# Hybrid decoder layer: attention, state-space branch, gated mixing and feed-forward

A Trainium2 kernel in raw Bass, and a series of changes to it. Each change is traced through the code, then its result is given.

The weights stream from DRAM as 329 chunks of `[P, 2048]`. ScalarE copies each half chunk into `whi` as float32r, VectorE subtracts that copy to form `wlo`, and TensorE accumulates products of high and low parts in four rotating PSUM tensors, `main`. VectorE drains those tensors and counts each drain in `bank_free`, which lets TensorE reuse a bank, while `pe_halves` counts the half chunks that TensorE has consumed. The attention steps and the state-space steps are interleaved with the projection chunks and use the remaining PSUM tensors `X01`, `X2` and `X3`. Each engine runs its own program with `Fori` loops, and only explicit semaphore waits order one engine against another.

## The inputs

The reference program's inputs, by name, type and shape:

~~~text
x: float32 [1, 256, 2048]
meta_tokens: float32 [16, 2048]
rel_bias: float32 [32, 32]
ln_in_g: float32 [2048]
ln_in_b: float32 [2048]
w_in: float32 [1, 2048, 17472]
b_in: float32 [1, 17472]
conv_w: float32 [1, 4, 6144]
conv_b: float32 [1, 6144]
dt_bias: float32 [1, 64]
a_log: float32 [1, 64]
d_skip: float32 [1, 64]
ssd_norm_w: float32 [1, 4096]
attn_sinks: float32 [1, 32]
w_attn_br: float32 [1, 2048, 2048]
w_ssd_br: float32 [1, 4096, 2048]
w_out: float32 [1, 2048, 2048]
ln1_g: float32 [1, 2048]
ln1_b: float32 [1, 2048]
w_up: float32 [1, 2048, 8192]
w_down: float32 [1, 8192, 2048]
ln2_g: float32 [1, 2048]
ln2_b: float32 [1, 2048]
~~~

## The kernel

This version passes the check below. Parts that the changes do not touch are left out, as marked.

~~~python
from contextlib import ExitStack
import numpy as np
import concourse.bass as bass
from concourse import mybir
F32 = mybir.dt.float32
F32R = mybir.dt.float32r
ALU = mybir.AluOpType
ACT = mybir.ActivationFunctionType
AXX = mybir.AxisListType.X
P = 128
D = 2048
SEQ = 256
META = 16
NTOK = META + SEQ
KT = D // P
HEADS, KVH, HD = 32, 8, 64
DIN = 4096
GROUPS = 8
EPG = 8
SH = 64
DFF = 8192
UT = 32
EPS = 1e-5
ALPHA = 2.0 ** 0.25
TAB = 416
NEG = -1e30
C_V, C_DT, C_K, C_QG, C_F1, C_PA, C_SSD, C_F2, C_PB, C_WO = 0, 4, 5, 9, 41, 47, 63, 143, 153, 185
C_UP = (201, 265)
C_DN = (233, 297)
CHUNKS = 329
T_V, T_DT, T_K, T_QG, T_F1, T_PA, T_SSD, T_F2, T_PB, T_WO = 0, 3, 4, 8, 40, 46, 62, 126, 136, 152
T_UP = (160, 200)
T_DN = (192, 232)
O_LNG, O_LNB, O_L1G, O_L1B, O_BQ, O_BK, O_BG, O_BX, O_CB, O_CW, O_NW = 0, 16, 32, 48, 64, 80, 84, 116, 164, 212, 404
NCOL = 436
R_SINK, R_BDT, R_DTB, R_ALOG, R_DSK = 0, 32, 96, 160, 224
NROW = 288
def build(nc, w, x, meta, consts, onehot, relb, cols, rows, bv, bz, lnrows, out):
    table = nc.dram_tensor("rel_table", (P, HEADS, TAB), F32, kind="Internal").ap()
    gates = nc.dram_tensor("gate_rows", (32, P, SEQ), F32, kind="Internal").ap()
    mixa = nc.dram_tensor("mix_a_rows", (16, P, SEQ), F32, kind="Internal").ap()
    base = -(-nc.sbuf_base // 128) * 128
    def place(name, shape, dt, at):
        size = 4 * int(np.prod(shape[1:]))
        assert base + at + size <= nc.sbuf_top, name
        return nc.alloc_sbuf_tensor_at(name, shape, dt, offset=base + at)
# ... lines 47 to 49 left out
    H = place("H", [P, KT, 2, NTOK], F32R, 65536)
    U = place("U", [P, UT, 2, SEQ], F32R, 100352)
# ... lines 52 to 66 left out
    F = at + 10368
# ... lines 68 to 74 left out
    V = place("V", [P, 3, 512], F32, F)
    K = place("K", [P, 4, NTOK], F32, F + 6144)
# ... lines 77 to 80 left out
    S = place("S", [P, 2, TAB], F32, F + 21824)
# ... lines 82 to 93 left out
    R = place("R", [P, EPG, P], F32, F + 21920)
    M = place("M", [P, EPG, P], F32, F + 26016)
# ... lines 96 to 109 left out
    with ctx:
        main = [ctx.enter_context(nc.psum_tensor(f"main{i}", [P, 512], F32)) for i in range(4)]
        X01 = ctx.enter_context(nc.psum_tensor("X01", [P, 1024], F32))
        X2 = ctx.enter_context(nc.psum_tensor("X2", [P, 512], F32))
        X3 = ctx.enter_context(nc.psum_tensor("X3", [P, 512], F32))
        def sem(name):
            return ctx.enter_context(nc.semaphore(name))
# ... lines 117 to 213 left out
            def load(s, slot):
                sp.wait_ge(lo_ready, 2 * s - 6)
                sp.dma_start(raw[:, slot, :], w[s]).then_inc(chunk_loaded[slot], 16)
# ... lines 217 to 220 left out
                def part(q0, q1, c0, key0, n, shift):
                    src = bass.AP(table.tensor, 2 * hp * TAB + q0 * (HEADS * TAB - 1) + shift + key0,
                                  [[HEADS * TAB - 1, q1 - q0], [TAB, 2], [1, n]])
                    sp.dma_start(b[q0:q1, :, c0:c0 + n], src).then_inc(bias_loaded[buf], 16)
# ... lines 225 to 248 left out
        def _(pe):
            def hi(h, a, b):
                return whi[:, h % 4, a:b]
            def lo(h, a, b):
                return wlo[:, h % 4, a:b]
            def feature_tile(s, cm4, bank, moving, moving_hi, k0=0, kn=KT, first=True, last=True, narrow=None):
                for h in range(2):
                    pe.wait_ge(lo_ready, 2 * s + h + 1)
                    for i in range(8):
                        k = 8 * h + i
                        a, b = i * P, (i + 1) * P
                        start, stop = first and k == 0, last and k == 15
                        if narrow is None:
                            pe.matmul(bank[:, :], hi(2 * cm4 + h, a, b), moving(k0 + k), start=start, stop=False)
                            m = pe.matmul(bank[:, 0:SEQ], lo(2 * cm4 + h, a, b), moving_hi(k0 + k),
                                          start=False, stop=stop)
                        else:
                            n = bank[:, 0:NTOK]
                            pe.matmul(n, hi(2 * cm4 + h, a, b), narrow(k, 0), start=start, stop=False)
                            pe.matmul(n, hi(2 * cm4 + h, a, b), narrow(k, 1), start=False, stop=False)
                            m = pe.matmul(n, lo(2 * cm4 + h, a, b), narrow(k, 0), start=False, stop=stop)
                    m.then_inc(pe_halves, 1)
            def token_chunk(s, cm4, banks, tokens, c, nchunks):
                for h in range(2):
                    pe.wait_ge(lo_ready, 2 * s + h + 1)
                    for i in range(2):
# ... lines 275 to 277 left out
                        for bank, tok in zip(banks, tokens):
# ... lines 279 to 281 left out
                            m = pe.matmul(o, tokens_of(k, 0, tok), lo(2 * cm4 + h, a, b), start=False, stop=stop)
                    m.then_inc(pe_halves, 1)
            def tokens_of(k, part, tok):
                if source[0] == "H":
                    return H[:, k, part, 0:META] if tok == 0 else H[:, k, part, META + (tok - 1) * P:META + tok * P]
                return U[:, k, part, (tok - 1) * P:tok * P]
# ... lines 288 to 295 left out
            for k in range(KT):
# ... lines 297 to 300 left out
                pe.transpose(bank[:, META:META + P], xt[:, 1, k * P:(k + 1) * P], ident)
                pe.transpose(bank[:, META + P:NTOK], xt[:, 2, k * P:(k + 1) * P], ident).then_inc(ln_turn, 1)
            pe.wait_ge(tab_loaded, 32)
            pe.matmul(X01[0:32, 0:TAB], rb[:, :], oh[:, :], start=True, stop=True).then_inc(tab_mm, 1)
# ... lines 305 to 309 left out
            for tok in range(3):
                o = main[3][0:META, 0:SH] if tok == 0 else main[3][:, tok * SH:(tok + 1) * SH]
                for k in range(KT):
# ... lines 313 to 315 left out
                    m = pe.matmul(o, tokens_of(k, 0, tok), lo(0, a, a + SH), start=False, stop=k == KT - 1)
            m.then_inc(pe_halves, 2)
            for c in range(4):
                pe.wait_ge(bank_free, T_K + c - 3)
                feature_tile(C_K + c, (C_K + c) % 4, main[(T_K + c) % 4], None, None, narrow=h_nar)
                if c == 3:
# ... lines 322 to 327 left out
                    pe.matmul(X2[:, 4 * SH:5 * SH], ones, dta[:, 1, :], start=True, stop=True).then_inc(dt_mm, 1)
            def scores(n, par, hp2):
                pe.wait_ge(bank_free, T_QG - 1 + 2 * hp2)
                pe.wait_ge(kv_cur, kv_count[0])
                if not (isinstance(n, int) and n == 0):
# ... lines 333 to 350 left out
            def head_out(n, b, kvc):
# ... lines 352 to 355 left out
                if par == 0 and not (isinstance(n, int) and n == 0):
                    pe.wait_ge(at_oh, n // 2 if isinstance(n, int) else half(n))
                    pe.wait_ge(at_ol, n // 2 if isinstance(n, int) else half(n))
                p0 = 64 * par
                v = lambda seg, rows_: vcur[0:rows_, seg, p0:p0 + 64]
# ... lines 361 to 380 left out
            def half(n):
                return nonlocal_half[0]
            def qg_steps(it, steps_of):
                for c in range(8):
                    pe.wait_ge(bank_free, 8 * it + T_QG + c - 3)
                    feature_tile(8 * it + C_QG + c, (C_QG + c) % 4, main[(T_QG + c) % 4], h_all, h_hi)
                    attention(it, c, steps_of)
            qg_steps(0, lambda c: c >= 0)
            with pe.Fori(1, 4) as it:
                qg_steps(it, lambda c: True)
            for c in range(6):
                pe.wait_ge(bank_free, T_F1 + c - 3)
                feature_tile(C_F1 + c, (C_F1 + c) % 4, main[(T_F1 + c) % 4], h_all, h_hi)
                attention(4, c, lambda c: c < 0)
            pe.wait_ge(at_oh, 16)
            pe.wait_ge(at_ol, 16)
            with pe.Fori(0, 4) as it:
                for c in range(4):
                    pe.wait_ge(bank_free, 4 * it + T_PA + c - 3)
                    feature_tile(4 * it + C_PA + c, (C_PA + c) % 4, main[(T_PA + c) % 4], u_all, u_high, k0=16)
            def turn_x(n_turn, n_act, src, cols_=3):
                pe.wait_ge(x_act, n_act)
                pe.wait_ge(x_tok, n_turn - 1)
                pe.transpose(X3[0:META, 0:P], src[:, 0:META], ident)
                m = pe.transpose(X3[:, P:2 * P], src[:, META:META + P], ident)
                if cols_ == 3:
                    m = pe.transpose(X3[:, 2 * P:3 * P], src[:, META + P:NTOK], ident)
                m.then_inc(x_turn, 1)
            def ssd_side(g, c, prev, par):
                q = None if prev is None else prev
                if c == 0 and prev is not None:
                    turn_x(5 * prev + 5, 6 * prev + 6, post[:, 1, :])
                if c == 1 and prev is not None:
                    pe.wait_ge(x_tok, 5 * prev + 5)
                    for t in range(2):
                        m = pe.matmul(X3[:, t * P:(t + 1) * P], bc[:, 0, META + t * P:META + (t + 1) * P],
                                      bc[:, 1, META + t * P:META + (t + 1) * P], start=True, stop=True)
                    m.then_inc(s_cb, 1)
                    pe.wait_ge(s_r, 2 * prev + 1)
                    if not isinstance(prev, int) or prev > 0:
                        pe.wait_ge(s_gh, 4 * prev)
                        pe.wait_ge(s_gl, 4 * prev)
                    for i in range(2):
                        m = pe.matmul(X01[:, i * 512:(i + 1) * 512], tri_after, R[:, 4 * i:4 * i + 4, :],
                                      start=True, stop=True)
                    m.then_inc(s_seg, 1)
                    pe.wait_ge(s_xs, 2 * prev + 1)
                    pe.matmul(X2[:, :], btok[0:META, 0, :], xs[0:META, :], start=True, stop=True).then_inc(s_stm, 1)
                if c == 2 and prev is not None:
                    pe.wait_ge(s_exp, 2 * prev + 1)
                    pe.wait_ge(s_r, 2 * prev + 2)
                    for i in range(2):
                        m = pe.matmul(X01[:, i * 512:(i + 1) * 512], tri_after, R[:, 4 * i:4 * i + 4, :],
                                      start=True, stop=True)
                    m.then_inc(s_seg, 1)
                    pe.wait_ge(s_xs, 2 * prev + 2)
                    pe.wait_ge(s_st, 3 * prev + 1)
# ... lines 438 to 467 left out
                    m.then_inc(s_gt, 1)
                if c >= 7 and g is not None:
                    turn_x(5 * g + c - 5, 6 * g + c - 4, post[:, (c - 7) % 2, :])
            def ssd_steps(g, prev):
                t0 = T_SSD + 8 * g
                for c in range(10):
                    s = C_SSD + 10 * g + c
                    cm4 = (C_SSD + 10 * gpar[0] + c) % 4
                    if c < 4:
                        if c == 0:
                            pe.wait_ge(bank_free, t0 - 2)
                        token_chunk(s, cm4, (main[T_SSD % 4], main[(T_SSD + 1) % 4]), (1, 2), c, 4)
                    else:
                        pe.wait_ge(bank_free, t0 + c - 2 - 3)
                        feature_tile(s, cm4, main[(T_SSD + c - 2) % 4], None, None, narrow=h_nar)
                    ssd_side(g, c, prev, 0)
            gpar = [0]
            ssd_steps(0, None)
            with pe.Fori(0, 3) as it:
                for i in range(2):
                    gpar[0] = 1 + i
                    ssd_steps(2 * it + 1 + i, 2 * it + i)
            gpar[0] = 7
            ssd_steps(7, 6)
            for c in range(10):
                pe.wait_ge(bank_free, T_F2 + c - 3)
                feature_tile(C_F2 + c, (C_F2 + c) % 4, main[(T_F2 + c) % 4], h_all, h_hi)
                ssd_side(None, c, 7, 1)
            pe.wait_ge(s_gh, 32)
            pe.wait_ge(s_gl, 32)
            with pe.Fori(0, 4) as it:
                for c in range(8):
                    if c % 2 == 0:
                        pe.wait_ge(bank_free, 4 * it + T_PB + c // 2 - 3)
                    feature_tile(8 * it + C_PB + c, (C_PB + c) % 4, main[(T_PB + c // 2) % 4], u_all, u_high,
                                 k0=16 * (c % 2), first=c % 2 == 0, last=c % 2 == 1)
            pe.wait_ge(mx_lo, 16)
            with pe.Fori(0, 2) as it:
                for c in range(8):
                    sb = c // 4
                    if c % 4 == 0:
                        pe.wait_ge(bank_free, 4 * it + T_WO + 2 * sb - 2)
                    token_chunk(8 * it + C_WO + c, (C_WO + c) % 4,
# ... lines 511 to 520 left out
            for f in range(2):
                if f == 1:
                    pe.wait_ge(pe_halves, 2 * C_UP[1])
                with pe.Fori(0, 8) as it:
                    for c in range(4):
# ... lines 526 to 535 left out
                                    (main[(T_DN[f] + 2 * sb) % 4], main[(T_DN[f] + 2 * sb + 1) % 4]), (1, 2),
                                    c % 8, 8)
                source[0] = "H"
        @block.scalar
        def _(act):
            def split_hi(s, cm4, count):
                for h in range(2):
                    if h == 0:
                        act.wait_ge(chunk_loaded[cm4], 16 * count)
                    if not (isinstance(s, int) and s < 2):
                        act.wait_ge(pe_halves, 2 * s + h - 3)
                    act.activation(whi[:, (2 * cm4 + h) % 4, :], raw[:, cm4, h * 1024:(h + 1) * 1024],
                                   ACT.Copy).then_inc(hi_ready, 1)
            def split_static(s):
                split_hi(s, s % 4, s // 4 + 1)
            def take_lo_side(s, t, bank, buf, bias_col=None):
                act.wait_ge(pe_halves, 2 * s + 2)
                if isinstance(t, int) and t < T_QG + 2:
                    pass
                else:
                    act.wait_ge(tmp_user[0], tmp_user[1])
                if bias_col is None:
                    i = act.activation(tmp[:, buf, :], bank[:, SEQ:512], ACT.Copy)
                else:
                    i = act.activation(tmp[:, buf, :], bank[:, SEQ:512], ACT.Identity, bias=bias_col)
                i.then_inc(half_out, 1)
            tmp_user = [None, None]
            act.dma_start(cm[:, :, :], consts).then_inc(const_loaded, 16)
            act.dma_start(col[:, :], cols).then_inc(const_loaded, 16)
            act.dma_start(row[:, :], rows.partition_broadcast(P)).then_inc(const_loaded, 16)
            act.dma_start(oh[:, :], onehot).then_inc(tab_loaded, 16)
            act.dma_start(rb[:, :], relb).then_inc(tab_loaded, 16)
            act.dma_start(bvr[:, :], bv.partition_broadcast(P)).then_inc(bv_loaded, 16)
            split_static(0)
            act.wait_ge(const_loaded, 48)
            for k in range(KT):
                act.wait_ge(ln_turn, k + 1)
                if k >= 2:
                    act.wait_ge(ln_lo, k - 1)
                act.activation(lt[:, k % 2, :], main[k % 4][:, 0:NTOK], ACT.Identity, bias=col[:, O_LNB + k:O_LNB + k + 1],
                               scale=col[:, O_LNG + k:O_LNG + k + 1]).then_inc(ln_aff, 1)
            act.wait_ge(tab_mm, 1)
            act.activation(tt[:, :], X01[0:32, 0:TAB], ACT.Copy).then_inc(tab_sb, 1)
            act.wait_ge(tab_sb, 1)
            act.dma_start(table.rearrange("q h n -> h q n"),
# ... lines 581 to 587 left out
            def attention(it, c, steps_of):
# ... lines 589 to 594 left out
                if steps_of(c - 2):
# ... lines 596 to 602 left out
                    act.activation(m[:, 6:8], m[:, 2:4], ACT.Exp,
                                   bias=row[:, bass.ds(R_SINK + n, 1)]).then_inc(at_exp, 1)
                if steps_of(c - 4):
                    n, b = 8 * it + c - 4, (c - 4) % 2
                    act.wait_ge(at_pt, n + 1)
                    if not (isinstance(n, int) and n < 2):
                        act.wait_ge(at_o, n - 1)
                    act.activation(ptb[:, b, :], X01[:, 512:896], ACT.Copy).then_inc(at_big, 1)
                if steps_of(c - 5) and (c - 5) % 2 == 1:
                    hp = 4 * it + (c - 6) // 2
                    act.wait_ge(at_o, 2 * hp + 2)
                    act.activation(U[:, bass.ds(hp + 16, 1), 0, :], X3[:, 0:SEQ].unsqueeze(1), ACT.Copy).then_inc(at_oh, 1)
            def qg_steps(it, first, steps_of):
                for c in range(8):
                    s, t = 8 * it + C_QG + c, 8 * it + T_QG + c
                    split_hi(s + 1, (C_QG + c + 1) % 4, 2 * it + (C_QG + c + 1) // 4 + 1)
                    if c % 2 == 0 and not (first and c == 0):
                        gp = 4 * it + c // 2 - 1
                        act.wait_ge(bank_free, 8 * it + T_QG + c)
                        act.dma_start(gates[gp], tmp[:, 1, :]).then_inc(g_stored[1], 16)
                    attention(it, c, steps_of)
                    i = c // 2
                    if c % 2 == 0:
                        tmp_user[:] = [bank_free, 8 * it + T_QG + 2 * i - 1]
                        take = not (first and c == 0)
                        b = col[:, bass.ds(O_BQ + 4 * it + i, 1)]
                    else:
                        tmp_user[:] = [g_stored[1], 16 * (4 * it + i)]
                        take = not (first and c == 1)
                        b = col[:, bass.ds(O_BG + 4 * it + i, 1)]
                    act.wait_ge(pe_halves, 2 * s + 2)
                    if take:
                        act.wait_ge(tmp_user[0], tmp_user[1])
                    act.activation(tmp[:, c % 2, :], main[(T_QG + c) % 4][:, SEQ:512], ACT.Identity,
                                   bias=b).then_inc(half_out, 1)
            qg_steps(0, True, lambda c: c >= 0)
            with act.Fori(1, 4) as it:
                qg_steps(it, False, lambda c: True)
            def store_gate(gp, buf):
                act.wait_ge(bank_free, (T_F1 + gp - 16 if gp < 22 else T_F2 + gp - 22) + 1)
                act.dma_start(gates[gp], tmp[:, buf, :]).then_inc(g_stored[buf], 16)
            for c in range(6):
                s = C_F1 + c
                split_static(s + 1)
                store_gate(15 + c, (1 + c) % 2)
                attention(4, c, lambda c: c < 0)
                act.wait_ge(pe_halves, 2 * s + 2)
                if c % 2 == 0:
                    if c > 0:
# ... lines 652 to 654 left out
                act.activation(tmp[:, c % 2, :], main[(T_F1 + c) % 4][:, SEQ:512], ACT.Identity,
                               bias=col[:, O_BG + 16 + c:O_BG + 17 + c]).then_inc(half_out, 1)
            def pa_steps(it, first):
                for c in range(4):
# ... lines 659 to 665 left out
                    else:
                        act.wait_ge(mix_ready, j)
                        act.dma_start(mixa[j - 1], tmp[:, (c + 1) % 2, :]).then_inc(mix_stored[(c + 1) % 2], 16)
                    act.dma_start(gin[:, c % 2, :], gates[j]).then_inc(gin_loaded[c % 2], 16)
                    act.wait_ge(gin_loaded[c % 2], 32 * it + 16 * (c // 2) + 16)
                    act.activation(gin[:, c % 2, :], gin[:, c % 2, :], ACT.Sigmoid).then_inc(gin_sig, 1)
                    act.wait_ge(pe_halves, 2 * s + 2)
                    if not (first and c < 2):
                        act.wait_ge(mix_stored[c % 2], 16 * (2 * it + c // 2))
                    act.activation(tmp[:, c % 2, :], main[(T_PA + c) % 4][:, SEQ:512], ACT.Copy).then_inc(half_out, 1)
            pa_steps(0, True)
            with act.Fori(1, 4) as it:
                pa_steps(it, False)
            def silu_tile(n, i):
                act.wait_ge(x_conv, 5 * n + 5)
                v = bc[:, i, :] if i < 2 else post[:, i % 2, :]
                act.activation(v, v, ACT.Silu).then_inc(x_act, 1)
            def copy_turned(n, i):
                act.wait_ge(x_turn, n + 1)
                if i == 0:
                    act.activation(btok[0:META, 0, :], X3[0:META, 0:P], ACT.Copy)
# ... lines 687 to 691 left out
            def ssd_side(g, c, prev, zb):
                if prev is not None:
                    if c == 0:
                        silu_tile(6 * prev + 5, 5)
                        copy_turned(5 * prev + 3, 3)
                    if c == 1:
                        copy_turned(5 * prev + 4, 4)
                    if c == 2:
                        act.wait_ge(s_seg, 2 * prev + 1)
                        act.activation(M[:, :, :], X01[:, :], ACT.Exp).then_inc(s_exp, 1)
                    if c == 3:
                        act.wait_ge(s_seg, 2 * prev + 2)
                        act.activation(R[:, :, :], X01[:, :], ACT.Exp).then_inc(s_exp, 1)
                if g is not None and c == 4:
                    act.wait_ge(bank_free, 8 * g + T_SSD + 2)
                    act.activation(z[:, zb, :, :], z[:, zb, :, :], ACT.Silu).then_inc(z_act, 1)
                if prev is not None and c in (5, 6):
                    t = c - 5
                    act.wait_ge(s_g, 4 * prev + 2 * t + 2)
                    if t == 1:
                        act.wait_ge(s_ss, 2 * prev + 1)
                    act.activation(xs[:, :], y[:, t, :], ACT.Square, scale=512.0 ** -0.5,
                                   accum_out=tiny[:, t:t + 1]).then_inc(s_ss, 1)
                if g is not None and c >= 5:
                    silu_tile(6 * g + c - 5, c - 5)
                if g is not None and c in (6, 8, 9):
                    i = max(0, c - 7)
                    copy_turned(5 * g + i, i)
                if prev is not None and c in (8, 9):
                    for j in (2 * c - 16, 2 * c - 15):
                        act.wait_ge(s_gt, 2 * prev + 2)
                        act.activation(U[:, bass.ds(4 * prev + j, 1), 0, :],
                                       X01[:, j * SEQ:(j + 1) * SEQ].unsqueeze(1), ACT.Copy,
                                       scale=col[:, bass.ds(O_NW + 4 * prev + j, 1)]).then_inc(s_gh, 1)
            def ssd_steps(g, prev, gp, it2, first=False):
                for c in range(10):
                    s = C_SSD + 10 * g + c
                    n = C_SSD + 10 * gp + c + 1
                    split_hi(s + 1, n % 4, 5 * it2 + n // 4 + 1)
                    if first and c == 0:
                        act.wait_ge(mix_ready, 16)
                        act.dma_start(mixa[15], tmp[:, 1, :]).then_inc(mix_stored[1], 16)
                        act.wait_ge(mix_stored[0], 128)
                        act.wait_ge(mix_stored[1], 128)
                    if c == 1:
                        if first:
                            act.wait_ge(mix_ready, 16)
                        else:
                            act.wait_ge(bank_free, 8 * g + T_SSD - 6)
                        act.dma_start(bzr[:, :], bz[bass.ds(g, 1), :].rearrange("a n -> (a n)").partition_broadcast(P)
                                      ).then_inc(bz_loaded, 16)
                    ssd_side(g, c, prev, (gp % 2))
# ... lines 744 to 807 left out
            for f in range(2):
                def up_steps(it, first):
                    for c in range(4):
# ... lines 811 to 816 left out
                        act.activation(tmp[:, c % 2, :], main[(T_UP[f] + c) % 4][:, SEQ:512],
                                       ACT.Copy).then_inc(half_out, 1)
                        act.wait_ge(u_f, j + 1)
                        act.activation(U[:, bass.ds(4 * it + c, 1), 0, :], tmp[:, c % 2, :].unsqueeze(1),
                                       ACT.Copy).then_inc(u_hi, 1)
                if f == 0:
                    up_steps(0, True)
# ... lines 824 to 843 left out
        def _(ve):
            def split_lo(s, cm4):
                for h in range(2):
                    ve.wait_ge(hi_ready, 2 * s + h + 1)
                    ve.tensor_tensor(wlo[:, (2 * cm4 + h) % 4, :], raw[:, cm4, h * 1024:(h + 1) * 1024],
                                     whi[:, (2 * cm4 + h) % 4, :].bitcast(F32), ALU.subtract).then_inc(lo_ready, 1)
# ... lines 850 to 873 left out
            for s in range(0, C_QG):
                split_lo(s + 1, (s + 1) % 4)
                if s == 3:
                    ve.wait_ge(pe_halves, 8)
                    ve.wait_ge(bv_loaded, 16)
                    for i in range(3):
                        n = n_of[i]
                        ve.tensor_tensor(V[0:n, i, :], main[i][0:n, :], bvr[0:n, :], ALU.add).then_inc(bank_free, 1)
                if s == C_DT:
                    ve.wait_ge(pe_halves, 2 * C_DT + 2)
                    dt_chain = [0]
                    def link(i):
                        dt_chain[0] += 1
                        i.then_inc(dt_raw, 1)
                        ve.wait_ge(dt_raw, dt_chain[0])
# ... lines 889 to 917 left out
                if s >= C_K:
                    m = s - C_K
                    ve.wait_ge(pe_halves, 2 * s + 2)
                    ve.tensor_scalar(K[:, m, :], main[(T_K + m) % 4][:, 0:NTOK], col[:, O_BK + m:O_BK + m + 1], None,
                                     ALU.add).then_inc(bank_free, 1)
            def attention(it, c, steps_of):
                if steps_of(c - 2):
                    n, b = 8 * it + c - 2, (c - 2) % 2
                    hb = ((c - 2) // 2) % 2
                    m = smx[:, b, :]
                    ve.wait_ge(at_s, n + 1)
                    ve.wait_ge(bias_loaded[hb], 96 * (2 * it + ((c - 2) // 4) + 1))
                    if not (isinstance(n, int) and n < 2):
                        ve.wait_ge(at_pt, n - 1)
                    ve.scalar_tensor_tensor(out=S[:, b, :], in0=X01[:, 0:TAB], scalar=HD ** -0.5,
                                            in1=bias[:, hb, b, :], op0=ALU.mult, op1=ALU.add).then_inc(at_sb, 1)
                    ve.wait_ge(at_sb, n + 1)
                    ve.tensor_reduce(m[:, 0:1], S[:, b, 0:144], AXX, ALU.max).then_inc(at_mx, 1)
                    ve.tensor_reduce(m[:, 1:2], S[:, b, 144:TAB], AXX, ALU.max).then_inc(at_mx, 1)
                    ve.wait_ge(at_mx, 2 * n + 2)
                    ve.tensor_scalar(m[:, 2:4], m[:, 0:2], row[:, bass.ds(R_SINK + n, 1)], -1.0, ALU.max,
                                     ALU.mult).then_inc(at_neg, 1)
                    if pend[0] is not None:
                        pend[0]()
                    ve.wait_ge(at_exp, 3 * n + 3)
                    ve.tensor_tensor(m[:, 8:10], m[:, 4:6], m[:, 6:8], ALU.add).then_inc(at_den, 1)
                    ve.wait_ge(at_den, 2 * n + 1)
                    ve.reciprocal(m[:, 10:12], m[:, 8:10]).then_inc(at_den, 1)
                if steps_of(c - 4):
                    n, b = 8 * it + c - 4, (c - 4) % 2
                    ve.wait_ge(at_pt, n + 1)
                    ve.tensor_copy(ptm[:, b, :], X2[0:META, 0:SEQ]).then_inc(at_met, 1)
                if steps_of(c - 5) and (c - 5) % 2 == 1:
                    hp = 4 * it + (c - 6) // 2
                    ve.wait_ge(at_oh, hp + 1)
                    u = U[:, bass.ds(hp + 16, 1), :, :]
                    ve.tensor_tensor(u[:, :, 1, :], X3[:, 0:SEQ].unsqueeze(1), u[:, :, 0, :].bitcast(F32),
                                     ALU.subtract).then_inc(at_ol, 1)
            pend = [None]
            def add_sides(t, bank, buf, done):
                ve.wait_ge(half_out, hcount(t))
                ve.tensor_tensor(tmp[:, buf, :] if done is not q_ready else qcur[:, qb[0], :], bank[:, 0:SEQ],
                                 tmp[:, buf, :], ALU.add).then_inc(bank_free, 1)
            qb = [0]
            def hcount(t):
                return t - T_QG + 1
            def qg_steps(it, steps_of):
                for c in range(8):
                    s = 8 * it + C_QG + c
                    split_lo(s + 1, (C_QG + c + 1) % 4)
                    attention(it, c, steps_of)
                    ve.wait_ge(half_out, 8 * it + c + 1)
                    bank = main[(T_QG + c) % 4]
                    if c % 2 == 0:
                        hp = 4 * it + c // 2
                        if not (isinstance(it, int) and it == 0 and c < 4):
                            ve.wait_ge(at_s, 2 * hp - 2)
                        ve.tensor_tensor(qcur[:, (c // 2) % 2, :], bank[:, 0:SEQ], tmp[:, 0, :],
                                         ALU.add).then_inc(bank_free, 1)
                    else:
                        ve.tensor_tensor(tmp[:, 1, :], bank[:, 0:SEQ], tmp[:, 1, :], ALU.add).then_inc(bank_free, 1)
            qg_steps(0, lambda c: c >= 0)
            with ve.Fori(1, 4) as it:
                qg_steps(it, lambda c: True)
            def gate_tile(c, T, h0):
                ve.wait_ge(half_out, h0 + c + 1)
                ve.tensor_tensor(tmp[:, c % 2, :], main[(T + c) % 4][:, 0:SEQ], tmp[:, c % 2, :],
                                 ALU.add).then_inc(bank_free, 1)
# ... lines 986 to 993 left out
            with ve.Fori(0, 4) as it:
                for c in range(4):
                    j = 4 * it + c
                    split_lo(4 * it + C_PA + c + 1, (C_PA + c + 1) % 4)
                    ve.wait_ge(half_out, 38 + j + 1)
                    ve.tensor_tensor(tmp[:, c % 2, :], main[(T_PA + c) % 4][:, 0:SEQ], tmp[:, c % 2, :],
                                     ALU.add).then_inc(bank_free, 1)
                    ve.wait_ge(bank_free, T_PA + j + 1)
                    ve.wait_ge(gin_sig, j + 1)
                    ve.tensor_tensor(tmp[:, c % 2, :], tmp[:, c % 2, :], gin[:, c % 2, :], ALU.mult).then_inc(mix_ready, 1)
            for b in range(2):
                ve.memset(pre[:, b, 0:3], 0.0).then_inc(x_pre, 1)
            ve.wait_ge(x_pre, 2)
            def x_tile(g, i, first):
                n = 6 * g + i
                b = i % 2
                ve.tensor_scalar(pre[:, b, 3:NTOK + 3], main[(T_SSD + 2 + i) % 4][:, 0:NTOK],
                                 col[:, bass.ds(O_BX + n, 1)], None, ALU.add).then_inc(bank_free, 1)
                ve.wait_ge(bank_free, 8 * g + T_SSD + i + 3)
                o = bc[:, i, :] if i < 2 else post[:, b, :]
                if i < 2:
                    if not first:
                        ve.wait_ge(s_co, 2 * g)
                        ve.wait_ge(s_cb, g)
                else:
                    if not (first and i < 4):
                        ve.wait_ge(x_turn, 5 * g + i - 3 if i >= 4 else 5 * g + i - 3 + 1)
                wc = lambda k: col[:, bass.ds(O_CW + 4 * n + k, 1)]
                ve.tensor_scalar(o, pre[:, b, 0:NTOK], wc(0), col[:, bass.ds(O_CB + n, 1)], ALU.mult,
                                 ALU.add).then_inc(x_conv, 2)
                for k in range(1, 4):
                    ve.wait_ge(x_conv, 5 * n + k + 1)
                    ve.scalar_tensor_tensor(out=o, in0=pre[:, b, k:k + NTOK], scalar=wc(k), in1=o, op0=ALU.mult,
                                            op1=ALU.add).then_inc(x_conv, 1)
            hb = lambda a, n: a.unsqueeze(2).broadcast_to([n, EPG, 64])
            h3 = lambda a: a.rearrange("p (h d) -> p h d", h=EPG)
            def ssd_side(g, c, prev, zb):
                if prev is None:
                    return
                if c == 2:
                    ve.wait_ge(s_cb, prev + 1)
                    ve.tensor_tensor(cbm[:, :, :], X3[:, 0:2 * P].rearrange("p (t l) -> p t l", t=2),
                                     tri_incl.unsqueeze(1).broadcast_to([P, 2, P]), ALU.mult).then_inc(s_cbm, 1)
                    ve.wait_ge(s_stm, 2 * prev + 1)
                    ve.tensor_copy(st[:, 0, :], X2[:, :]).then_inc(s_st, 1)
                    ve.wait_ge(s_cbm, prev + 1)
                    ve.wait_ge(s_exp, 2 * prev + 1)
                    ve.tensor_tensor(M[:, :, :], M[:, :, :], cbm[:, 0, :].unsqueeze(1).broadcast_to([P, EPG, P]),
                                     ALU.mult).then_inc(s_m, 1)
                if c == 3:
                    ve.wait_ge(s_stm, 2 * prev + 2)
                    ve.wait_ge(s_st, 3 * prev + 1)
                    ve.tensor_tensor(h3(st[:, 1, :]), h3(st[:, 0, :]), hb(etot[:, bass.ds(8 * prev, 8)], P),
                                     ALU.mult).then_inc(s_st, 1)
                    ve.wait_ge(s_co, 2 * prev + 1)
                    ve.tensor_tensor(h3(yo[:, :]), h3(X3[:, :]), hb(ea[:, 0, bass.ds(8 * prev, 8)], P),
                                     ALU.mult).then_inc(s_yo, 1)
                    ve.wait_ge(s_st, 3 * prev + 2)
                    ve.tensor_tensor(st[:, 1, :], X2[:, :], st[:, 1, :], ALU.add).then_inc(s_st, 1)
                    ve.wait_ge(s_exp, 2 * prev + 2)
                    ve.tensor_tensor(R[:, :, :], R[:, :, :], cbm[:, 1, :].unsqueeze(1).broadcast_to([P, EPG, P]),
                                     ALU.mult).then_inc(s_m, 1)
                if c in (4, 5):
                    t = c - 4
                    ve.wait_ge(s_yd, 2 * prev + t + 1)
                    ve.wait_ge(s_yo, 2 * prev + t + 1)
                    ve.tensor_tensor(y[:, t, :], X2[:, :], yo[:, :], ALU.add).then_inc(s_y, 1)
                    if t == 0:
                        ve.wait_ge(s_y, 2 * prev + 1)
                        ve.wait_ge(s_co, 2 * prev + 2)
                        ve.tensor_tensor(h3(yo[:, :]), h3(X3[:, :]), hb(ea[:, 1, bass.ds(8 * prev, 8)], P),
                                         ALU.mult).then_inc(s_yo, 1)
                if c in (8, 9):
                    ve.wait_ge(s_gh, 4 * prev + 2 * (c - 8) + 2)
                    for j in (2 * c - 16, 2 * c - 15):
                        u = U[:, bass.ds(4 * prev + j, 1), :, :]
                        ve.scalar_tensor_tensor(out=u[:, :, 1, :], in0=X01[:, j * SEQ:(j + 1) * SEQ].unsqueeze(1),
                                                scalar=col[:, bass.ds(O_NW + 4 * prev + j, 1)],
                                                in1=u[:, :, 0, :].bitcast(F32), op0=ALU.mult,
                                                op1=ALU.subtract).then_inc(s_gl, 1)
            def ssd_steps(g, prev, gp, first=False):
                for c in range(10):
                    s = C_SSD + 10 * g + c
                    split_lo(s + 1, (C_SSD + 10 * gp + c + 1) % 4)
                    ssd_side(g, c, prev, gp % 2)
                    if c == 3:
                        ve.wait_ge(pe_halves, 2 * s + 2)
                        ve.wait_ge(bz_loaded, 16 * g + 16)
                        for t in range(2):
                            ve.tensor_tensor(z[:, gp % 2, t, :], main[(T_SSD + t) % 4][:, :], bzr[:, :],
                                             ALU.add).then_inc(bank_free, 1)
                    if c >= 4:
                        ve.wait_ge(pe_halves, 2 * s + 2)
                        x_tile(g, c - 4, first)
            ssd_steps(0, None, 0, True)
# ... lines 1089 to 1096 left out
            with ve.Fori(0, 4) as it:
                for c in range(8):
                    split_lo(8 * it + C_PB + c + 1, (C_PB + c + 1) % 4)
                    if c % 2 == 1:
                        j = 4 * it + c // 2
                        b = (c // 2) % 2
                        ve.wait_ge(half_out, 64 + j + 1)
                        ve.tensor_tensor(tmp[:, b, :], main[(T_PB + c // 2) % 4][:, 0:SEQ], tmp[:, b, :],
                                         ALU.add).then_inc(bank_free, 1)
                        ve.wait_ge(bank_free, T_PB + j + 1)
                        ve.wait_ge(gin_sig, 16 + j + 1)
                        ve.tensor_tensor(tmp[:, b, :], tmp[:, b, :], gin2[:, b, :], ALU.mult).then_inc(gsum, 1)
                        ve.wait_ge(gsum, j + 1)
                        ve.tensor_tensor(tmp[:, b, :], tmp[:, b, :], mixin2[:, b, :], ALU.add).then_inc(mix_ready, 1)
                        ve.wait_ge(mx_hi, j + 1)
                        hh = H[:, bass.ds(j, 1), :, META:NTOK]
# ... lines 1113 to 1122 left out
            with ve.Fori(0, 2) as it:
                for c in range(8):
                    split_lo(8 * it + C_WO + c + 1, (C_WO + c + 1) % 4)
                    if c % 4 == 3:
                        ve.wait_ge(pe_halves, 2 * (8 * it + C_WO + c) + 2)
                        for t in range(2):
                            n = 4 * it + T_WO + 2 * (c // 4) + t
# ... lines 1130 to 1144 left out
            for f in range(2):
                with ve.Fori(0, 8) as it:
                    for c in range(4):
                        j = 32 * f + 4 * it + c
                        b = c % 2
                        split_lo(4 * it + C_UP[f] + c + 1, (C_UP[f] + c + 1) % 4)
                        ve.wait_ge(half_out, 80 + j + 1)
                        ve.tensor_tensor(tmp[:, b, :], main[(T_UP[f] + c) % 4][:, 0:SEQ], tmp[:, b, :],
                                         ALU.add).then_inc(bank_free, 1)
# ... lines 1154 to 1162 left out
                def down_steps(it, n16, last):
                    for c in range(n16):
                        if not (last and c == n16 - 1):
                            split_lo(16 * it + C_DN[f] + c + 1, (C_DN[f] + c + 1) % 4)
                        if c % 8 == 7:
                            ve.wait_ge(pe_halves, 2 * (16 * it + C_DN[f] + c) + 2)
                            for t in range(2):
                                n = 4 * it + T_DN[f] + 2 * (c // 8) + t
# ... lines 1171 to 1198 left out
            def inv_sqrt(k, n):
                pool.wait_ge(ln_eps, k + 1)
                pool.tensor_tensor(rstd[:, 0:n], rstd[:, 0:n], mhalf[:, 0:1].broadcast_to([P, n]), ALU.pow).then_inc(ln_rstd, 1)
# ... lines 1202 to 1211 left out
            def values(it, first):
                if not first:
                    pool.wait_ge(at_o, 8 * it)
                pool.tensor_copy(vcur[0:META, 0, :], V[0:META, 0, bass.ds(128 * it, 128)])
                pool.tensor_copy(vcur[:, 1:3, :], V[:, 1:3, bass.ds(128 * it, 128)]).then_inc(kv_cur, 1)
# ... lines 1217 to 1241 left out
            def decay_rows(prev, t):
                hs = bass.ds(8 * prev, 8)
                pool.tensor_tensor(R[:, :, :], dta[:, 1 + t, hs].unsqueeze(2).broadcast_to([P, EPG, P]),
                                   tri_incl.unsqueeze(1).broadcast_to([P, EPG, P]), ALU.mult).then_inc(s_r, 1)
# ... lines 1246 to 1287 left out
            def link(i):
                n[0] += 1
                i.then_inc(res_ops, 1)
                pool.wait_ge(res_ops, n[0])
# ... lines 1292 to 1315 left out
def kernel(**inputs):
# ... lines 1317 to 1320 left out
    O = {"ga": 0, "gs": 2048, "q": 4096, "k": 6144, "v": 6656, "z": 7168, "x": 11264, "B": 15360, "C": 16384, "dt": 17408}
    order = [4 * (2 * m + par) + g for m in range(4) for g in range(4) for par in range(2)]
    qcols = np.concatenate([np.arange(h * 64, h * 64 + 64) for h in order])
    def feat(mat):
        return mat.reshape(16, P, P).transpose(1, 0, 2).reshape(P, 2048)
    def toks(mat):
        return mat.reshape(4, P, 512).transpose(1, 0, 2).reshape(P, 2048)
    stream = np.empty((CHUNKS, P, 2048), np.float32)
    i = [0]
    def put(c):
        stream[i[0]] = c
        i[0] += 1
    def put_toks(mat, n):
        for c in range(n):
            put(toks(mat[c * 512:(c + 1) * 512]))
# ... lines 1336 to 1375 left out
    def col(v, n):
        return v.reshape(n, P).T
# ... lines 1378 to 1401 left out
    for name, v in arrays.items():
        v = np.ascontiguousarray(v)
        data[f"in_{name}"] = v
        args.append(nc.dram_tensor(f"in_{name}", v.shape, F32, kind="ExternalInput").ap())
    args.append(nc.dram_tensor("out_0", (SEQ, D), F32, kind="ExternalOutput").ap())
# ... lines 1407 to 1410 left out
~~~

## The check

Each version is built for the chip and then run in the instruction-level simulator with its race detector on. The run must end, and the outputs must be finite and agree with the reference within bounds. A version can fail by a data race (a PSUM bank conflict among them), a semaphore race, a deadlock, NaN or inf, wrong values, a read of memory that it has not written, or a refusal by the build. The simulator fills memory that was never written with NaN and refuses most reads of bytes that still belong to an earlier tile.

## Change 1, to the kernel above

~~~diff
--- before.py
+++ after.py
@@ -1064,8 +1064,8 @@
                         ve.tensor_tensor(h3(yo[:, :]), h3(X3[:, :]), hb(ea[:, 1, bass.ds(8 * prev, 8)], P),
                                          ALU.mult).then_inc(s_yo, 1)
                 if c in (8, 9):
-                    ve.wait_ge(s_gh, 4 * prev + 2 * (c - 8) + 2)
                     for j in (2 * c - 16, 2 * c - 15):
+                        ve.wait_ge(s_gh, 4 * prev + j + 1)
                         u = U[:, bass.ds(4 * prev + j, 1), :, :]
                         ve.scalar_tensor_tensor(out=u[:, :, 1, :], in0=X01[:, j * SEQ:(j + 1) * SEQ].unsqueeze(1),
                                                 scalar=col[:, bass.ds(O_NW + 4 * prev + j, 1)],
~~~

The change moves the Vector engine's wait on `s_gh` inside the loop over `j`, so each subtraction waits for its own count instead of both waiting for the pair's. Two things are to be checked: whether `s_gh` at `4 * prev + j + 1` covers the `U` block that subtraction reads, and whether ScalarE and VectorE never access the same bank of `X01` at once.

ScalarE copies `for j in (2 * c - 16, 2 * c - 15)`: blocks 0 and 1 at step 8, blocks 2 and 3 at step 9, each with `.then_inc(s_gh, 1)`. A side starts from `4 * prev`, and ScalarE's queue is a strict FIFO, so `4 * prev + j + 1` is reached when block `j` of `U` is written. Subtraction `j` reads only that block, as `u[:, :, 0, :]`, so its operand in `U` is complete.

`X01` is `[P, 1024]` float32, which is 4096 bytes per partition, or two banks. Blocks 0 and 1 are columns 0-255 and 256-511, both in the first bank and on all 128 partitions. At `4 * prev + 1` VectorE may start reading block 0. ScalarE's next instruction copies block 1, and its only wait, `s_gt` at `2 * prev + 2`, was already met for block 0.

No wait orders those two reads. The Trainium skill's page "PSUM — Partial Sum Buffer" forbids two engines in one bank and quadrant at once, reads and disjoint columns included, and says colliding reads return wrong data on the chip.

Verdict: it fails with a data race.

Result: the version failed with a data race.

~~~text
PsumBankConflict: PSUM bank conflict (core 0): DVE READ(X01) and the earlier Activation READ(X01) both use PSUM bank 4, partitions 0-31, and nothing orders them: the earlier instruction is Activation instruction #498 and engine DVE is only synchronized with Activation instructions through #497. Two engines may not access one 2048-byte PSUM bank within the same 32-partition quadrant at the same time, reads included and whether or not their bytes overlap (here partitions 0-127 on Activation and 0-127 on DVE): the bank is one single-ported RAM per partition and the hardware does not arbitrate. On trn2 the NEFF runs to completion and NRT reports TRAINIUM_NC_ERROR_TYPE_PSUM_COLLISION (NRT_EXEC_COMPLETED_WITH_ERR, code 1004), a colliding read can return corrupted data and a colliding Activation or DVE write is mostly dropped; measured for every pairing of a PE write, an Activation read or write and a DVE read or write in one block, clean across quadrants and across banks. Order the two with a semaphore wait, or put them on different banks. (neuron-cc's scheduler fences such pairs, in a pass concourse does not run; Tile serializes the accesses to each PSUM bank.)
[cut]
~~~

## Change 2, to the kernel above

~~~diff
--- before.py
+++ after.py
@@ -400,14 +400,14 @@
                     feature_tile(4 * it + C_PA + c, (C_PA + c) % 4, main[(T_PA + c) % 4], u_all, u_high, k0=16)
             def turn_x(n_turn, n_act, src, cols_=3):
                 pe.wait_ge(x_act, n_act)
-                pe.wait_ge(x_tok, n_turn - 1)
+                if not (isinstance(n_turn, int) and n_turn == 1):
+                    pe.wait_ge(x_tok, n_turn - 1)
                 pe.transpose(X3[0:META, 0:P], src[:, 0:META], ident)
                 m = pe.transpose(X3[:, P:2 * P], src[:, META:META + P], ident)
                 if cols_ == 3:
                     m = pe.transpose(X3[:, 2 * P:3 * P], src[:, META + P:NTOK], ident)
                 m.then_inc(x_turn, 1)
-            def ssd_side(g, c, prev, par):
-                q = None if prev is None else prev
+            def ssd_side(g, c, prev):
                 if c == 0 and prev is not None:
                     turn_x(5 * prev + 5, 6 * prev + 6, post[:, 1, :])
                 if c == 1 and prev is not None:
@@ -417,9 +417,7 @@
                                       bc[:, 1, META + t * P:META + (t + 1) * P], start=True, stop=True)
                     m.then_inc(s_cb, 1)
                     pe.wait_ge(s_r, 2 * prev + 1)
-                    if not isinstance(prev, int) or prev > 0:
-                        pe.wait_ge(s_gh, 4 * prev)
-                        pe.wait_ge(s_gl, 4 * prev)
+                    pe.wait_ge(bank_free, 8 * prev + T_SSD + 8)
                     for i in range(2):
                         m = pe.matmul(X01[:, i * 512:(i + 1) * 512], tri_after, R[:, 4 * i:4 * i + 4, :],
                                       start=True, stop=True)
@@ -480,7 +478,7 @@
                     else:
                         pe.wait_ge(bank_free, t0 + c - 2 - 3)
                         feature_tile(s, cm4, main[(T_SSD + c - 2) % 4], None, None, narrow=h_nar)
-                    ssd_side(g, c, prev, 0)
+                    ssd_side(g, c, prev)
             gpar = [0]
             ssd_steps(0, None)
             with pe.Fori(0, 3) as it:
@@ -492,7 +490,7 @@
             for c in range(10):
                 pe.wait_ge(bank_free, T_F2 + c - 3)
                 feature_tile(C_F2 + c, (C_F2 + c) % 4, main[(T_F2 + c) % 4], h_all, h_hi)
-                ssd_side(None, c, 7, 1)
+                ssd_side(None, c, 7)
             pe.wait_ge(s_gh, 32)
             pe.wait_ge(s_gl, 32)
             with pe.Fori(0, 4) as it:
@@ -548,17 +546,6 @@
                                    ACT.Copy).then_inc(hi_ready, 1)
             def split_static(s):
                 split_hi(s, s % 4, s // 4 + 1)
-            def take_lo_side(s, t, bank, buf, bias_col=None):
-                act.wait_ge(pe_halves, 2 * s + 2)
-                if isinstance(t, int) and t < T_QG + 2:
-                    pass
-                else:
-                    act.wait_ge(tmp_user[0], tmp_user[1])
-                if bias_col is None:
-                    i = act.activation(tmp[:, buf, :], bank[:, SEQ:512], ACT.Copy)
-                else:
-                    i = act.activation(tmp[:, buf, :], bank[:, SEQ:512], ACT.Identity, bias=bias_col)
-                i.then_inc(half_out, 1)
             tmp_user = [None, None]
             act.dma_start(cm[:, :, :], consts).then_inc(const_loaded, 16)
             act.dma_start(col[:, :], cols).then_inc(const_loaded, 16)
@@ -937,8 +924,6 @@
                     ve.wait_ge(at_mx, 2 * n + 2)
                     ve.tensor_scalar(m[:, 2:4], m[:, 0:2], row[:, bass.ds(R_SINK + n, 1)], -1.0, ALU.max,
                                      ALU.mult).then_inc(at_neg, 1)
-                    if pend[0] is not None:
-                        pend[0]()
                     ve.wait_ge(at_exp, 3 * n + 3)
                     ve.tensor_tensor(m[:, 8:10], m[:, 4:6], m[:, 6:8], ALU.add).then_inc(at_den, 1)
                     ve.wait_ge(at_den, 2 * n + 1)
@@ -953,14 +938,6 @@
                     u = U[:, bass.ds(hp + 16, 1), :, :]
                     ve.tensor_tensor(u[:, :, 1, :], X3[:, 0:SEQ].unsqueeze(1), u[:, :, 0, :].bitcast(F32),
                                      ALU.subtract).then_inc(at_ol, 1)
-            pend = [None]
-            def add_sides(t, bank, buf, done):
-                ve.wait_ge(half_out, hcount(t))
-                ve.tensor_tensor(tmp[:, buf, :] if done is not q_ready else qcur[:, qb[0], :], bank[:, 0:SEQ],
-                                 tmp[:, buf, :], ALU.add).then_inc(bank_free, 1)
-            qb = [0]
-            def hcount(t):
-                return t - T_QG + 1
             def qg_steps(it, steps_of):
                 for c in range(8):
                     s = 8 * it + C_QG + c
@@ -1017,7 +994,7 @@
                         ve.wait_ge(s_cb, g)
                 else:
                     if not (first and i < 4):
-                        ve.wait_ge(x_turn, 5 * g + i - 3 if i >= 4 else 5 * g + i - 3 + 1)
+                        ve.wait_ge(x_turn, 5 * g + (i - 2 if i >= 4 else i - 3))
                 wc = lambda k: col[:, bass.ds(O_CW + 4 * n + k, 1)]
                 ve.tensor_scalar(o, pre[:, b, 0:NTOK], wc(0), col[:, bass.ds(O_CB + n, 1)], ALU.mult,
                                  ALU.add).then_inc(x_conv, 2)
~~~

The change guards `X01` by `bank_free` instead of `s_gh` and `s_gl`, alters the `x_turn` counts in `x_tile`, skips the first `x_tok` wait, and deletes uncalled helpers and an unused argument. Two things are to be checked: whether `bank_free` at `8 * prev + T_SSD + 8` implies that every earlier reader of `X01` has finished, and whether each `post` buffer is transposed before `x_tile` rewrites it.

In VectorE's step 9 of group `prev`, `ssd_side` precedes `x_tile`. For side `prev - 1` it waits for `s_gh` at `4 * prev`, so ScalarE's four copies from `X01` are done, and the `Exp` reads before them in its FIFO. VectorE then reads blocks 2 and 3, and tile 5 raises `bank_free`: two `z` tiles and six `x` tiles make `8 * prev + T_SSD + 8`. VectorE is also a strict FIFO, so its own reads are behind that count. For `prev` 0, TensorE has already passed `pe.wait_ge(at_oh, 16)` and `pe.wait_ge(at_ol, 16)`, which follow attention's reads. The count is reachable, because `turn_x` at step 0 already waits for tile 5's activation.

Turns `5*g + 2` to `5*g + 5` read `post` 0, 1, 0, 1 for tiles 2 to 5. Tiles 2 and 3 overwrite what turns `5*g - 1` and `5*g` read, which is `i - 3`. Tiles 4 and 5 overwrite what turns `5*g + 2` and `5*g + 3` read, which is `i - 2`. The new counts equal these. TensorE runs turns `5*g + 2` and `5*g + 3` at steps 7 and 8, before the chunks of steps 8 and 9 for which tiles 4 and 5 already wait on `pe_halves`, so the raised counts are reachable. The skipped `x_tok` wait was for 0.

Verdict: it passes the check.

Result: the version passed the check.

## Change 3, on top of change 2

~~~diff
--- before.py
+++ after.py
@@ -417,7 +417,9 @@
                                       bc[:, 1, META + t * P:META + (t + 1) * P], start=True, stop=True)
                     m.then_inc(s_cb, 1)
                     pe.wait_ge(s_r, 2 * prev + 1)
-                    pe.wait_ge(bank_free, 8 * prev + T_SSD + 8)
+                    if not isinstance(prev, int) or prev > 0:
+                        pe.wait_ge(s_gh, 4 * prev)
+                        pe.wait_ge(s_gl, 4 * prev)
                     for i in range(2):
                         m = pe.matmul(X01[:, i * 512:(i + 1) * 512], tri_after, R[:, 4 * i:4 * i + 4, :],
                                       start=True, stop=True)
~~~

The change replaces the `bank_free` wait before the first `X01` matmuls of `ssd_side` with waits on `s_gh` and `s_gl`, skipped when `prev` is the integer 0. Two things are to be checked: whether `4 * prev` on both semaphores covers every read of `X01` for the preceding group, and whether the attention phase's reads of `X01` are already ordered before the matmuls when `prev` is 0.

At steps 8 and 9 ScalarE copies two blocks of `X01` each, four `s_gh` increments per side, and VectorE reads the same blocks with four `s_gl` increments. After side `prev - 1` both stand at `4 * prev`, and the last increment on each belongs to block 3. The `Exp` reads of `X01` come at steps 2 and 3, earlier in ScalarE's strict FIFO. These reads run in group `prev`, while TensorE waits at step 1 of the next group, so both counts are reachable.

The loop passes `2 * it + i` as `prev`, and the later calls pass 6 and 7. The value 0 occurs in the first trip, where the waits ask for 0 and hold nothing back. Attention's printed reads of `X01` end with head 31: VectorE's `S` at `it` 4, `c` 1, and ScalarE's `ptb` copy at `c` 3. The sixteenth `at_oh` and `at_ol` belong to `hp` 15 at `c` 4, behind those reads on each engine. TensorE waits for 16 on both before the `C_PA` loop, so the first `X01` matmuls of `ssd_side` follow every such read.

Verdict: it passes the check.

Result: the version passed the check.
